# A change to a kernel

A Trainium2 kernel in Tile. Each change is traced through the code before it is run; then its result is given, and at the end why.

## The inputs

From the reference program:

~~~python
D_MODEL = 1024
BATCH = 1
SEQ = 1024
DEPTH = 1
DEC_BATCH = 8
DEC_SEQ = 16
PAST_LEN = 512
CHUNK = 64
BAND_CHUNKS = 8
WINDOW = BAND_CHUNKS * CHUNK
ATT_HEADS = 16
ATT_HEAD_DIM = 64
ATT_WIDTH = ATT_HEADS * ATT_HEAD_DIM
MAX_REL = 256
SSD_WIDTH = 2 * D_MODEL
SSD_HEAD_DIM = 64
SSD_HEADS = SSD_WIDTH // SSD_HEAD_DIM
SSD_GROUPS = 4
SSD_STATE = 128
CONV_WIDTH = 4
CONV_CH = SSD_WIDTH + 2 * SSD_GROUPS * SSD_STATE
N_BRANCH = 2
EPS = 1e-6
IN_SIZES = (ATT_WIDTH, ATT_WIDTH, ATT_WIDTH, ATT_WIDTH, SSD_WIDTH, CONV_CH, SSD_HEADS, N_BRANCH * D_MODEL)
IN_DIM = sum(IN_SIZES)
IN_SPLITS = tuple(int(v) for v in np.cumsum(IN_SIZES)[:-1])
kernel_name = "hybrid_chunkband_ssd_streaming_step"
_drawn_inputs = setup_inputs
def setup_inputs(seed: int = 0) -> dict:
    key = jax.random.key(seed)
    ks = jax.random.split(key, 32)
    f32 = jnp.float32
    rows = min(WINDOW, PAST_LEN)
    nrm = lambda k, shp, sc: jax.random.normal(k, shp, f32) * sc
    dt0 = jnp.exp(jax.random.uniform(ks[20], (DEPTH, SSD_HEADS), f32, np.log(1e-3), np.log(1e-1)))
    return {
        "x_prompt": nrm(ks[0], (BATCH, SEQ, D_MODEL), 1.0),
        "x_sample": nrm(ks[1], (DEC_BATCH, DEC_SEQ, D_MODEL), 1.0),
        "c_prompt": nrm(ks[2], (BATCH, D_MODEL), 1.0),
        "c_sample": nrm(ks[3], (DEC_BATCH, D_MODEL), 1.0),
        "cache_k": nrm(ks[4], (DEPTH, DEC_BATCH, rows, ATT_HEADS, ATT_HEAD_DIM), 1.0),
        "cache_v": nrm(ks[5], (DEPTH, DEC_BATCH, rows, ATT_HEADS, ATT_HEAD_DIM), 1.0),
        "state_conv": nrm(ks[6], (DEPTH, DEC_BATCH, CONV_WIDTH - 1, CONV_CH), 1.0),
        "state_ssm": nrm(ks[7], (DEPTH, DEC_BATCH, SSD_HEADS, SSD_HEAD_DIM, SSD_STATE), 0.5),
        "norm_g": 1.0 + nrm(ks[8], (DEPTH, D_MODEL), 0.02),
        "w_ada": nrm(ks[9], (DEPTH, D_MODEL, 3 * D_MODEL), 0.5 * D_MODEL ** -0.5),
        "b_ada": nrm(ks[10], (DEPTH, 3 * D_MODEL), 0.01),
        "w_in": nrm(ks[11], (DEPTH, D_MODEL, IN_DIM), D_MODEL ** -0.5),
        "q_norm_g": 1.0 + nrm(ks[12], (DEPTH, ATT_HEAD_DIM), 0.02),
        "k_norm_g": 1.0 + nrm(ks[13], (DEPTH, ATT_HEAD_DIM), 0.02),
        "rel_bias": nrm(ks[14], (DEPTH, ATT_HEADS, 2 * MAX_REL + 1), 0.1),
        "w_att_proj": nrm(ks[15], (DEPTH, ATT_WIDTH, D_MODEL), ATT_WIDTH ** -0.5),
        "conv_w": nrm(ks[16], (DEPTH, CONV_WIDTH, CONV_CH), CONV_WIDTH ** -0.5),
        "conv_b": nrm(ks[17], (DEPTH, CONV_CH), 0.01),
        "dt_bias": dt0 + jnp.log(-jnp.expm1(-dt0)),
        "a_log": jnp.log(jax.random.uniform(ks[18], (DEPTH, SSD_HEADS), f32, 1.0, 16.0)),
        "d_skip": 1.0 + nrm(ks[19], (DEPTH, SSD_HEADS), 0.1),
        "ssd_norm_g": 1.0 + nrm(ks[21], (DEPTH, SSD_WIDTH), 0.02),
        "w_ssd_proj": nrm(ks[22], (DEPTH, SSD_WIDTH, D_MODEL), SSD_WIDTH ** -0.5),
        "w_out": nrm(ks[23], (DEPTH, D_MODEL, D_MODEL), D_MODEL ** -0.5),
    }
def setup_inputs(seed=0):
    import zlib
    import numpy as np
    out = dict(_drawn_inputs(seed))
    spreads = {}
    factors = {'cache_k': 8.0,
     'cache_v': 7.56,
     'q_norm_g': 8.0,
     'k_norm_g': 2.81,
     'rel_bias': 8.0,
     'conv_b': 3.789,
     'd_skip': 4.985,
     'ssd_norm_g': 8.0}
    for name, (base, spread) in spreads.items():
        noise = np.random.default_rng([zlib.crc32(name.encode()), seed]).standard_normal(out[name].shape)
        drawn = base * np.exp(spread * noise) if base else spread * noise
        out[name] = __import__('jax').numpy.asarray(drawn.astype(out[name].dtype))
    for name, factor in factors.items():
        out[name] = (out[name] * factor).astype(out[name].dtype)
    return out
~~~

## The kernel

This version passes the check below. Parts that the changes do not touch are left out, as marked.

~~~python
from contextlib import ExitStack
import concourse.bass as bass
import concourse.tile as tile
from concourse import mybir
from concourse._compat import with_exitstack
F32 = mybir.dt.float32
F32R = mybir.dt.float32r
AF = mybir.ActivationFunctionType
ALU = mybir.AluOpType
P = 128
D = 1024
KT = D // P
NP = 1024
NB = 8
NS = 16
NT = NP + NB * NS
G3 = NT // 3
NH = 16
HD = 64
NU = NH // 2
NPAIR = 16
NG = 4
PPG = NPAIR // NG
NCV = 24
HALO = 3
RW = HALO + NP + NB * (HALO + NS)
EPS = 1e-6
AHEAD = 2
GATED = (0, 1, 2, 4, 5, 6, 8, 9, 10, 13)
BIG = -1e30
COLS = 53184
QCOLS = 1024
VCOLS = 6 * 1024
RCOLS = 16 * NT + 5 * 1024 + 32
FCOLS = COLS - RCOLS - QCOLS - VCOLS
NQ = 3 * P
NQL = NQ + 32
C_ID, C_U, C_UB, C_ONE, C_BLK, C_BM, C_SEL, C_S4, C_PAR = 0, 128, 256, 384, 512, 640, 648, 680, 712
NCONST = 714
PARAMS = [("norm_g", KT), ("b_ada", 24), ("conv_w", NCV * 4), ("conv_b", NCV), ("qk_g", 2), ("dskip", NPAIR),
          ("ssd_g", NPAIR), ("dt_bias", 32), ("a_log", 32)]
NPAR = sum(w for _, w in PARAMS)
class NoSlot(Exception):
    pass
class Arena:
    def __init__(self, base, cols):
        self.base = base
        self.cols = cols
        self.live = {}
        self.freed = []
        self.tags = {}
        self.clock = 0
        self.now = [0.0]
    def set_layout(self, start, spec):
        slots = {}
        at = start
        for tag, n, size in spec:
            slots[tag] = []
            for _ in range(n):
                slots[tag].append((at, size))
                at += size
        assert at <= self.cols, at
        return slots
    def alloc(self, slots, tag, cols, cold=None):
        best = None
        for at, size in slots[tag]:
            assert cols <= size, (tag, cols, size)
            if any(a < at + size and at < a + s for a, s in self.live.items()):
                continue
# ... lines 70 to 81 left out
        _, at, size = best
        self.live[at] = size
        self.tags[at] = tag
        return at
    def release(self, at):
        size = self.live.pop(at)
        self.clock += 1
        self.freed = [x for x in self.freed if not (at <= x[0] and x[0] + x[1] <= at + size)]
        self.freed.append((at, size, self.clock, self.tags[at], self.now[0]))
class Buf:
    def __init__(self, arena, at, cols):
        self.arena, self.at, self.cols = arena, at, cols
        v = arena.base[:, at:at + cols]
        if v.dtype == F32R:
            self.r, self.ap = v, v.bitcast(F32)
        else:
            self.ap = v
    def free(self):
        self.arena.release(self.at)
@with_exitstack
def trunk_kernel(ctx: ExitStack, tc: tile.TileContext, h):
    nc = tc.nc
    sb = ctx.enter_context(tc.tile_pool(name="sb", bufs=1))
    psd = ctx.enter_context(tc.tile_pool(name="psd", bufs=2, space=bass.MemoryType.PSUM))
    psg = ctx.enter_context(tc.tile_pool(name="psg", bufs=4, space=bass.MemoryType.PSUM))
    pss = ctx.enter_context(tc.tile_pool(name="pss", bufs=1, space=bass.MemoryType.PSUM))
    drp = ctx.enter_context(tc.tile_pool(name="drp", bufs=1, space=bass.MemoryType.DRAM))
    base = sb.tile([P, FCOLS], F32, name="arena")
    arena = Arena(base, FCOLS)
    rbase = sb.tile([P, RCOLS], F32R, name="rarena")
    rarena = Arena(rbase, RCOLS)
    class Part:
        def __init__(self, name, cols, side):
            self.name, self.cols, self.side = name, cols, side
            self.arena, self.pool = Arena(None, cols), None
        def phase(self, name, dtype):
            assert not self.arena.live
            self.close()
            with tc.using_default_side(self.side):
                self.pool = tc.tile_pool(name=f"{self.name}_{name}", bufs=1)
                self.arena.base = self.pool.__enter__().tile([P, self.cols], dtype, name=f"{self.name}a_{name}")
        def close(self):
            if self.pool is not None:
                self.pool.__exit__(None, None, None)
    qpart, vpart = Part("q", QCOLS, "left"), Part("v", VCOLS, "right")
# ... lines 127 to 130 left out
    uid = [0]
    def nm(s):
        uid[0] += 1
        return f"{s}{uid[0]}"
    def pg(cols=512):
        return psg.tile([P, 512], F32, tag="g", name=nm("g"))[:, :cols]
    fixed = [0]
    def fix(cols):
        a = fixed[0]
        fixed[0] += cols
        return base[:, a:a + cols]
    cst = fix(NCONST)
    cpar = fix(NPAR)
    par, at = {}, 0
# ... lines 145 to 168 left out
    XW = 3 * 288 + 2 * 256
    L_RAW = arena.set_layout(fixed[0], [("raw", 2, 1024)])
    L_ATT = arena.set_layout(Z0, [("Q", 1, 16 * P), ("T", 5, NT), ("S", 10, 640), ("U", 2, 640), ("K", 4, 512), ("q", 1, 256), ("d", 1, 256),
                                  ("k", 1, 128), ("p", 1, 128), ("n", 2, 36 + 3 * 16), ("t", 6, 14)])
    L_ATT["Z"] = L_ATT["T"][2:]
    L_SSD = arena.set_layout(Z0, [("X", 1, XW), ("R", 2, 1184), ("t", 8, 36), ("x2", 1, 256), ("pad", 1, 320), ("T", 9, NT), ("Y", 1, 1184), ("H", 1, 1024),
                                  ("g", 3, G3), ("x", 1, 256)])
    L_SSD["x"] += L_SSD.pop("x2")
    L_HEAD = dict(L_SSD, T=[x for x in L_SSD["T"] if x[0] + x[1] <= Z0 + 7 * NT])
    L_START = arena.set_layout(Z0, [("T", 11, NT), ("ada", 5, 1024), ("e", 2, 256)])
    L_TAIL = arena.set_layout(Z0, [("T", 15, NT)])
    L_SM = arena.set_layout(Z0 + 15 * NT, [("e", 2, 384)])
    L_H = rarena.set_layout(H0, [("h", 16, NT)])
    L_W = rarena.set_layout(W0, [("w", 4, 1024)])
    L_WA = rarena.set_layout(W0, [("w", 2, 1024)])
    L_QR = rarena.set_layout(W0 + 2 * 1024, [("q", 3, 1024)])
    L_Q = qarena.set_layout(0, [("q", 1, 1024)])
    L_W3 = varena.set_layout(0, [("w", 2, 3 * 1024)])
    L_W7 = varena.set_layout(0, [("w", 2, 7 * NQL)])
    L_QS = qarena.set_layout(0, [("ada", 1, 1024)])
    L_VA = varena.set_layout(0, [("ada", 6, 1024)])
    L_VT = varena.set_layout(0, [("T", 5, 1184)])
    v_open = [False]
    def alloc(lay, tag, cols, cold=None):
        if lay is L_Q:
            try:
                return alloc(L_QR, tag, cols)
            except NoSlot:
                pass
        if lay is L_SSD and tag == "H":
            try:
                return Buf(qarena, qarena.alloc(L_QS, "ada", cols), cols)
            except NoSlot:
                pass
        if lay is L_Q or lay is L_QS:
            return Buf(qarena, qarena.alloc(lay, tag, cols), cols)
        if lay is L_W3 or lay is L_W7 or lay is L_VT or lay is L_VA:
            return Buf(varena, varena.alloc(lay, tag, cols), cols)
        if lay is L_H or lay is L_W or lay is L_WA or lay is L_QR:
            return Buf(rarena, rarena.alloc(lay, tag, cols, cold), cols)
        if (lay is L_SSD or lay is L_HEAD or lay is L_TAIL) and tag == "T" or lay is L_HEAD and tag == "Y":
            if v_open[0]:
                try:
                    return alloc(L_VT, "T", cols)
                except NoSlot:
                    pass
        return Buf(arena, arena.alloc(lay, tag, cols), cols)
    q_phase("start", F32)
    v_phase("start", F32)
    blocked = [""]
    def walloc(lay, tag, cols):
        while True:
            try:
                return alloc(lay, tag, cols)
            except NoSlot as x:
                blocked[0] = str(x)
                yield None
# ... lines 226 to 234 left out
    att_d = drp.tile([NU, P, NT], F32, name="att_d")
    y_d = drp.tile([NPAIR, P, NT], F32, name="y_d")
    acs_d = drp.tile([32, NT], F32, name="acs_d")
    eacs_d = drp.tile([32, NT], F32, name="eacs_d")
    gate_d = drp.tile([16, P, NT], F32, name="gate_d")
    def rsqrt_small(v):
        late(nc.gpsimd.memset(v[2], -0.5))
        nc.gpsimd.tensor_tensor(v[1], v[0], v[2], ALU.pow)
        for _ in range(2):
            nc.gpsimd.tensor_tensor(v[2], v[1], v[1], ALU.mult)
            nc.gpsimd.tensor_tensor(v[2], v[2], v[0], ALU.mult)
            nc.gpsimd.tensor_scalar(v[2], v[2], -0.5, 1.5, ALU.mult, ALU.add)
            nc.gpsimd.tensor_tensor(v[1], v[1], v[2], ALU.mult)
# ... lines 248 to 251 left out
    def job(*raw):
        jobs.append([len(parts) + i for i in range(len(raw))])
        parts.extend(raw)
    def w_ahead():
        while not hold[0] and loaded[0] < len(parts) and len(wraw) < 2:
            b = alloc(L_RAW, "raw", 1024)
            x = parts[loaded[0]]
            dma(b.ap[:, :x.shape[1]], x)
            wraw[loaded[0]] = b
            loaded[0] += 1
    def w_split(i, keep=lambda x: x, cold=None):
        n = len(jobs[i])
        if n == 4:
            return w_split_last(i, keep)
        if i not in wsplit:
            lay = L_W3 if n == 3 else L_WA if 0 < i < jobs_att[0] else L_W
            hi = alloc(lay, "w", n * 1024, cold)
# ... lines 269 to 275 left out
        w_ahead()
        b = wraw.pop(jobs[i][j])
        c = slice(j * 1024, (j + 1) * 1024)
        keep(nc.scalar.activation(hi.r[:, c], b.ap, AF.Copy))
# ... lines 280 to 283 left out
    def w_split_last(i, keep):
        n = NQL
        if i not in wsplit:
            hi = alloc(L_W7, "w", 7 * n)
            wsplit[i] = [hi, alloc(L_W7, "w", 7 * n), 0]
# ... lines 289 to 292 left out
        w_ahead()
        b = wraw.pop(jobs[i][j])
        pieces = [(hi.r, hi.ap, lo.r, 2 * j * n, 0, 2 * n if j < 3 else n)]
        if j == 3:
            pieces.append((row.r, row.ap, row.r[:, n:], 0, n, n))
        for h_, f_, l_, o, r, w in pieces:
            keep(nc.scalar.activation(h_[:, o:o + w], b.ap[:, r:r + w], AF.Copy))
            keep(nc.vector.tensor_tensor(l_[:, o:o + w], b.ap[:, r:r + w], f_[:, o:o + w], ALU.subtract))
        b.free()
        wsplit[i][2] = j + 1
        w_ahead()
    def w_left(i):
        return i < len(jobs) and (i not in wsplit or wsplit[i][2] < len(jobs[i]))
    def get_w(i):
        while w_left(i):
            w_split(i)
        return wsplit[i][:2]
    def w_wait(i):
        while w_left(i):
            try:
                w_split(i)
            except NoSlot as x:
                blocked[0] = str(x)
                yield None
        return wsplit[i][:2]
    def w_next(i, keep=lambda x: x):
        if w_left(i + 1):
            try:
                w_split(i + 1, keep, "q")
            except NoSlot:
                pass
    def w_done(i):
        hi, lo = wsplit.pop(i)[:2]
        if i not in handed:
            hi.free()
            lo.free()
    handed = set()
    def w_over(i, k):
        c = {3: slice(0, 512), 5: slice(512, 768), 7: slice(768, 1024)}[k]
        if k == 3:
            w_next(i)
            if i + 1 >= len(jobs) or i + 1 in wsplit or len(jobs[i]) > 1 or len(jobs[i + 1]) > 1 or jobs[i + 1][0] not in wraw:
                return
            handed.add(i)
            wsplit[i + 1] = wsplit[i][:2] + [1]
        elif i not in handed:
            return
        hi, lo, _ = wsplit[i + 1]
        b = wraw[jobs[i + 1][0]]
        nc.scalar.activation(hi.r[:, c], b.ap[:, c], AF.Copy)
        nc.vector.tensor_tensor(lo.r[:, c], b.ap[:, c], hi.ap[:, c], ALU.subtract)
        if k == 7:
            wraw.pop(jobs[i + 1][0]).free()
            w_ahead()
    widx = [0]
    att_left = [2 * NU]
    job(h["wall"][0])
    for u in range(NU - 1):
        job(*(h["wall"][1 + 4 * u + i] for i in range(3)))
        job(h["wall"][4 + 4 * u])
    job(*(h["wlast"][i] for i in range(4)))
    jobs_att = [len(jobs)]
    for x in [h["wall"][i] for i in range(29, 85)] + [h["watt"][i] for i in range(8)] + [h["wssd"][i] for i in range(16)] \
            + [h["wout"][i] for i in range(8)]:
        job(x)
    def dense(ops, evict, nk=KT, outs=1, last=False, wide=False, order=(0, 1, 2), other=False):
        i = widx[0]
        widx[0] += 1
        hi, lo = yield from w_wait(i)
        if len(jobs[min(i + 1, len(jobs) - 1)]) > 3:
            w_next(i)
        def mm(ps, o, g, k, parts=(0, 1)):
            tok = slice(g * G3, (g + 1) * G3)
            wc = slice((k * outs + o) * P, (k * outs + o + 1) * P)
            kh, kl = ops[k]
            if 0 in parts:
                nc.tensor.matmul(ps, hi.r[:, wc], kh.r[:, tok], start=k == 0, stop=False)
                nc.tensor.matmul(ps, hi.r[:, wc], kl.r[:, tok], start=False, stop=False)
            if 1 in parts:
                nc.tensor.matmul(ps, lo.r[:, wc], kh.r[:, tok], start=False, stop=k == nk - 1)
        for o in range(outs):
            if wide or (last and o == outs - 1):
                if wide or other:
                    acc = [pg(G3) for _ in range(3)]
                else:
                    sp = pss.tile([P, 2, 512], F32, tag="s", name=nm("s"))
                    acc = [psd.tile([P, G3], F32, tag="d", name=nm("d")) for _ in range(2)] + [sp[:, 0, :G3]]
                for k in range(nk):
                    while len(ops) <= k:
                        blocked[0] = "operand"
                        yield None
                    for g in range(3):
                        mm(acc[g], o, g, k)
                        if k == nk - 1:
                            yield from evict(o, g, slice(g * G3, (g + 1) * G3), acc[g]) or ()
                        yield 3 * 162.5
                    if last and o == outs - 1:
                        for x in ops[k]:
                            x.free()
                    if k == 2 and o == 0:
                        w_next(i)
                continue
            for g in order:
                if g == 2 and att_left[0] == 0:
                    ps = pg(G3)
                else:
                    ps = psd.tile([P, G3], F32, tag="d", name=nm("d"))
                for k in range(nk):
                    while len(ops) <= k:
                        blocked[0] = "operand"
                        yield None
                    mm(ps, o, g, k)
                    if nk == KT and g == order[-1] and k in (3, 5, 7):
                        w_over(i, k)
                    yield 3 * 162.5
                yield from evict(o, g, slice(g * G3, (g + 1) * G3), ps) or ()
                if o == 0 and (g == 0 or len(jobs[min(i + 1, len(jobs) - 1)]) > 1):
                    w_next(i)
        w_done(i)
    def dense_tok(evict):
        i = widx[0]
        widx[0] += 1
        hi, lo = yield from w_wait(i)
        n = NQ if len(jobs[i]) == 3 else NQL
        for t in range(9):
            ps = pg(n) if i == 1 and t == 2 else psd.tile([P, n], F32, tag="d", name=nm("d"))
            tok = slice(t * P, (t + 1) * P)
            ks = [7, 0, 1, 2, 3, 4, 5, 6] if n == NQL and t == 8 else range(KT)
            for j, k in enumerate(ks):
                if n == NQL and k == 7:
                    row = wsplit[i][3]
                    wh, wl = row.r[:, :n], row.r[:, n:2 * n]
                else:
                    wh, wl = hi.r[:, k * n:(k + 1) * n], lo.r[:, k * n:(k + 1) * n]
                kh, kl = hops[k]
                nc.tensor.matmul(ps, kh.r[:, tok], wh, start=j == 0, stop=False)
                nc.tensor.matmul(ps, kh.r[:, tok], wl, start=False, stop=False)
                nc.tensor.matmul(ps, kl.r[:, tok], wh, start=False, stop=j == KT - 1)
                yield 3 * 173.0 * n / NQ
                if n == NQL and t == 8 and k == 7:
                    row.free()
                    w_next(i, late)
            yield from evict(t, ps)
            if t in (2, 4, 6):
                w_next(i, late)
        w_done(i)
    ct_ = alloc(L_START, "e", 256)
    dma(ct_.ap, h["cT"])
    xs_in = []
    for k in range(KT):
        b = alloc(L_START, "T", NT)
        dma(b.ap, h["xT"][k])
        xs_in.append(b)
    dma(cst, h["const"])
    dma(cpar, h["par"])
    wada = []
    def ada_load(k):
        ws = [alloc(L_VA if 2 < k < 6 else L_QS if (k, i) == (2, 1) else L_START, "ada", 1024) for i in range(2)]
        for i, w in enumerate(ws):
            dma(w.ap, h["wada1"][k][:, i * 1024:(i + 1) * 1024])
        wada.append(ws)
    ada_load(0)
    w01 = [alloc(L_W, "w", 1024) for _ in range(2)]
    wsplit[0] = w01 + [1]
    hold[0] = True
    wraw[0] = alloc(L_RAW, "raw", 1024)
    dma(wraw[0].ap, parts[0])
    loaded[0] = 1
    for k in range(1, 6):
        ada_load(k)
# ... lines 463 to 473 left out
    s3 = silc.rearrange("p (j b) -> p j b", b=32)
    groups = [slice(g * G3, (g + 1) * G3) for g in range(3)]
    NO = 48
    acc = alloc(L_START, "T", NT)
    sq = [alloc(L_START, "T", NT) for _ in range(2)]
    pa = pg(9 * NO)
    pf = pg()
    late(nc.scalar.activation(acc.ap, xs_in[0].ap, AF.Square))
    for k in range(1, KT):
        s_ = sq[k % 2]
        for tok in groups if k == KT - 1 else (slice(0, NT),):
            late(nc.scalar.activation(s_.ap[:, tok], xs_in[k].ap[:, tok], AF.Square))
            late(nc.vector.tensor_tensor(acc.ap[:, tok], acc.ap[:, tok], s_.ap[:, tok], ALU.add))
        x = xs_in[k].ap
        for o in (() if k < 2 else (0, 512) if k == KT - 1 else (0,)):
            late(nc.tensor.matmul(pf, x[:, :P], x[:, o:o + 512], start=True, stop=True))
    for j in range(9):
        late(nc.tensor.matmul(pa[:, j * NO:(j + 1) * NO], acc.ap[:, j * P:(j + 1) * P], ones[:, :NO], start=True, stop=True))
    pa = pa.rearrange("p (j c) -> p j c", c=NO)[:, :, 0]
    def mod_cols(ps, w, width, late=late):
        for k in range(KT):
            j = k % 4
            c, o = divmod(k, KT // len(w))
            o *= width
            late(nc.tensor.matmul(ps[32 * j:32 * j + 32, :], s3[:, k, :], w[c].ap[:, o:o + width], start=k < 4, stop=k >= 4,
                                  tile_position=(0, 32 * j)))
    def mod_sum(p2, me, js, late=late):
        for i, j in enumerate(js):
            late(nc.tensor.matmul(p2[:, 9 * i:9 * i + 9], me[:, i * P:(i + 1) * P], sel4, start=True, stop=True))
    def mod_bias(p2, js, late=late):
        for i, j in enumerate(js):
            late(nc.vector.tensor_scalar(m3[:, j, :], p2[:, 9 * i:9 * i + 9], par["b_ada"][:, j:j + 1], None, ALU.add))
    ms, mp, p2s = {}, {}, {}
    def mod_a(k, copy=True):
        w = wada[k]
        ps = mp[k] = pg(256)
        ms[k] = alloc(L_START, "e", 256)
        mod_cols(ps, w, 256)
        for x in w:
            x.free()
        if copy:
            mod_copy(k)
    def mod_copy(k):
        late(nc.scalar.activation(ms[k].ap, mp.pop(k), AF.Copy))
    def mod_b(k):
        p2 = p2s[k] = pg(18)
        me = ms.pop(k)
        mod_sum(p2, me.ap, (k, 8 + k))
        me.free()
    def mod_c(k):
        p2 = p2s.pop(k)
        late(nc.scalar.activation(m3[:, k, :], p2[:, :9], AF.Identity, bias=par["b_ada"][:, k:k + 1]))
        late(nc.scalar.activation(a3[:, k, :], p2[:, 9:18], AF.Identity, scale=par["norm_g"][:, k:k + 1],
                                  bias=par["b_ada"][:, 8 + k:9 + k]))
    def samples(x):
        return x.ap[:, NP:].rearrange("p (b q) -> p b q", q=NS)
    def norm_x(k):
        x = xs_in[k]
        late(nc.vector.tensor_tensor(x.ap, x.ap, rbc.ap, ALU.mult))
    ht = {}
    def h_samples(k):
        x, t = xs_in[k], alloc(L_START, "T", NT)
        ht[k] = t
        ts_ = samples(t)
        late(nc.vector.tensor_tensor(ts_, samples(x), a3[:, k, 1:].unsqueeze(2).to_broadcast([P, NB, NS]), ALU.mult))
        late(nc.vector.tensor_tensor(ts_, ts_, m3[:, k, 1:].unsqueeze(2).to_broadcast([P, NB, NS]), ALU.add))
    def h_hi(k, c):
        late(nc.scalar.activation(hhi[k].r[:, c], xs_in[k].ap[:, c], AF.Identity, scale=a3[:, k, 0:1], bias=m3[:, k, 0:1]))
    def h_rest(k):
        x, t = xs_in[k], ht[k]
        late(nc.scalar.activation(t.ap[:, :NP], x.ap[:, :NP], AF.Identity, scale=a3[:, k, 0:1], bias=m3[:, k, 0:1]))
        x.free()
    def h_smp(k):
        late(nc.scalar.activation(hhi[k].r[:, NP:], ht[k].ap[:, NP:], AF.Copy))
    def h_low(k):
        late(nc.vector.tensor_tensor(hlo[k].r, ht[k].ap, hhi[k].ap, ALU.subtract))
    first = []
    def z_mm(k, wpart, hop, gs=(0, 1, 2)):
        for g in gs:
            late(nc.tensor.matmul(first[g], w01[wpart].r[:, k * P:(k + 1) * P], hop[k].r[:, groups[g]],
                                  start=k == 0 and wpart == 0 and hop is hhi, stop=k == KT - 1 and hop is hlo))
    v = [sq[1].ap[:, i * 9:(i + 1) * 9] for i in range(4)]
    def w01_high(c):
        late(nc.scalar.activation(w01[0].r[:, c], wraw[0].ap[:, c], AF.Copy))
    def w01_low(c):
        late(nc.vector.tensor_tensor(w01[1].r[:, c], wraw[0].ap[:, c], w01[0].ap[:, c], ALU.subtract))
# ... lines 560 to 570 left out
    rp = [psd.tile([P, G3], F32, tag="d", name=nm("d")) for _ in range(2)] + [pg(G3)]
    for g, tok in enumerate(groups):
# ... lines 573 to 582 left out
        if g < 2:
            w01_high(slice(256 + 384 * g, 640 + 384 * g))
    acc.free()
    sq[1].free()
    h_samples(0)
    norm_x(1)
    h_smp(0)
    sp = pss.tile([P, 2, 512], F32, tag="s", name=nm("s"))
    first.extend([sp[:, 0, :G3], sp[:, 1, :G3], pg(G3)])
    def w_high(j):
        late(nc.scalar.activation(wsplit[1][0].r[:, j * 1024:(j + 1) * 1024], wraw[1 + j].ap, AF.Copy))
    def w_low2(j):
        hi, lo, _ = wsplit[1]
        b = wraw.pop(1 + j)
        c = slice(j * 1024, (j + 1) * 1024)
        late(nc.vector.tensor_tensor(lo.r[:, c], b.ap, hi.ap[:, c], ALU.subtract))
        b.free()
    for k in range(KT):
        if k == 0:
# ... lines 602 to 616 left out
            w01_low(slice(256, 1024))
            wraw.pop(0).free()
            z_mm(0, 1, hhi)
            mod_b(2)
# ... lines 621 to 630 left out
        else:
# ... lines 632 to 652 left out
            z_mm(k, 0, hlo)
        ht.pop(k).free()
        if k == 0:
            mod_a(3, False)
# ... lines 657 to 670 left out
    def ev_z(z, keep=lambda x: x):
        def ev(o, g, tok, ps):
            keep(nc.scalar.activation(z.ap[:, tok], ps, AF.Tanh, scale=0.5))
            keep(nc.vector.scalar_tensor_tensor(z.ap[:, tok], z.ap[:, tok], 1.0, ps, ALU.add, ALU.mult))
        return ev
# ... lines 676 to 679 left out
    def ready(cond):
        while not cond():
            yield -1.0
    def until(t):
        while clock[0] < t:
            yield -1.0
    def pause(t):
        yield from until(clock[0] + t)
    def stored(*bufs):
        def wait():
            yield from pause(9000)
            for b in bufs:
                b.free()
        urgent.append(wait())
    def step(lst):
        for g in list(lst):
            try:
                c = next(g)
            except StopIteration:
                lst.remove(g)
                return True
            if c is not None and c >= 0:
                clock[0] += c
                credit[0] -= c
                return True
        return False
    def run(items):
        idle = 0
        for dgen, up, pp, ratio in items:
            urgent.extend(up)
            paced.extend(pp)
            while True:
                while step(urgent) or (credit[0] > 0 and step(paced)):
# ... lines 713 to 715 left out
                except StopIteration:
                    break
                if c is not None:
                    clock[0] += c
                    credit[0] = min(max(credit[0], -1000.0) + c * ratio, 2500.0)
# ... lines 721 to 734 left out
    def token_sums(w32, rows, s, dst):
        ps = pg(G3)
        for g in range(3):
            nc.tensor.matmul(ps[32 * g:32 * g + 32, :], w32, s.ap[:, g * G3:(g + 1) * G3], start=True, stop=True,
                             tile_position=(0, 32 * g))
        nc.scalar.activation(s.ap[:96, :G3], ps[:96, :], AF.Copy)
        yield 1280
        for g in range(3):
            dma(dst[:, g * G3:(g + 1) * G3], s.ap[32 * g:32 * g + rows, :G3])
        s.free()
    def rsqrt_dram(d0, d1, nrow, width, b):
        n = nrow * 9
        v = [b.ap[:, i * n:(i + 1) * n] for i in range(3)]
        yield from pause(2300)
        dma(v[0], d0.rearrange("a b -> (a b)").rearrange("(p j) -> p j", p=P))
        nc.gpsimd.tensor_scalar(v[0], v[0], 1.0 / width, EPS, ALU.mult, ALU.add)
        rsqrt_small(v)
        yield from pause(6500 + 220 * n)
        dma(d1.rearrange("a b -> (a b)").rearrange("(p j) -> p j", p=P), v[1])
        b.free()
        yield from pause(2300)
    sfree = [0.0]
    dts = {}
    def ev_first():
        yield from pause(9500)
        for g in (2, 0, 1):
            yield from pause(2500)
            ev_z(z_first, late)(0, g, groups[g], first[g])
    urgent.append(ev_first())
    zs = {0: z_first}
    def attention(u):
# ... lines 766 to 768 left out
        def dense_gen():
# ... lines 770 to 775 left out
            def ev(t, ps):
                while t == 8 and "turned" not in st:
                    blocked[0] = "q and k of the first tokens"
                    yield None
# ... lines 780 to 797 left out
        def prelude():
            bias = []
            for i, (t0, n) in enumerate(((0, 4), (4, 4), (8, 1))):
# ... lines 801 to 822 left out
                if i < 2:
                    tok = slice(t0 * P, (t0 + n) * P)
                    for j, (hi, lo) in enumerate(((qh, ql), (kh, kl))):
                        g = par["qk_g"][:, j:j + 1]
                        ps = pg()
                        for s in range(n):
                            o = o0 + (2 * s + j) * P
# ... lines 830 to 837 left out
                else:
# ... lines 839 to 841 left out
                    yield from pause(600)
                    ps = pg(2 * P)
                    for j in range(2):
                        nc.tensor.transpose(ps[:, j * P:(j + 1) * P], qk.ap[:, j * P:(j + 1) * P], ident)
# ... lines 846 to 863 left out
        def done():
            st["left"] -= 1
            att_left[0] -= 1
            if st["left"] == 0:
                dma(att_d[u], st["z"].ap)
                for n in ("z", "v"):
                    st[n].free()
        def exps(p, sm_, e):
            nc.scalar.activation(p, p, AF.Exp, bias=sm_[:, 4 + e:5 + e], scale=-1.0, accum_out=sm_[:, 6 + e:7 + e])
            nc.vector.reciprocal(sm_[:, 8 + e:9 + e], sm_[:, 6 + e:7 + e])
            nc.vector.tensor_scalar(p, p, sm_[:, 8 + e:9 + e], None, ALU.mult)
        def negated(p, least, ps, bap):
            late(nc.vector.tensor_tensor_reduce(p, ps, bap, -1.0, 3.0e38, ALU.add, ALU.min, least))
        def transposed(p, pt, nt):
            for j in range(0, nt, 4):
                n = min(4, nt - j)
                ps = pg()
                for s in range(n):
                    nc.tensor.transpose(ps[:, s * P:(s + 1) * P], p[:, (j + s) * P:(j + s + 1) * P], ident)
                if j == 0:
                    nc.scalar.activation(pt[:, j * P:(j + n) * P], ps[:, :n * P], AF.Copy)
                else:
                    nc.vector.tensor_copy(pt[:, j * P:(j + n) * P], ps[:, :n * P])
        def prompt():
# ... lines 888 to 892 left out
            def weigh(js, po):
# ... lines 894 to 903 left out
                for j in js:
                    for x, _ in place.pop(j):
                        if not any(x is y for q in place.values() for y, _ in q):
                            x.free()
                return cost
            ROUNDS = (
# ... lines 910 to 915 left out
            for pieces, js, ts in ROUNDS:
# ... lines 917 to 927 left out
                if js:
                    po = pg(len(js) * P)
                    cost += weigh(js, po)
                for m in sorted({x[0] for x in pieces}):
                    if m not in place:
                        at = {0: 4 * P, 2: 2 * P}.get(m, 0)
                        if m in (2, 3):
                            place[m] = [(x, at) for x, _ in place[3 - m]]
                        else:
                            place[m] = []
                            for e in range(2):
                                place[m].append(((yield from walloc(lay, "S", 640)), at))
                    if m not in mins:
                        mins[m] = yield from walloc(lay, "t", 14)
                if pieces:
                    ps = pss.tile([P, 2, 512], F32, tag="s", name=nm("s"))
                    banks = [[ps[:, e, :] for e in range(2)], [pg() for _ in range(2)]]
                for m, c, w, k, o in pieces:
                    qs = slice(m * P, m * P + P)
# ... lines 947 to 957 left out
                for m, c, w, k, o in pieces:
# ... lines 959 to 966 left out
                    if c + w == n * P:
                        if w < n * P:
                            nc.vector.tensor_tensor(sm_[:, 4:6], sm_[:, 0:2], sm_[:, 2:4], ALU.min)
                        for e in range(2):
                            x, at = place[m][e]
                            exps(x.ap[:, at:at + n * P], sm_, e)
                        mins.pop(m).free()
                        probs[m] = t
                        if m == 7:
# ... lines 976 to 979 left out
        def sample():
# ... lines 981 to 985 left out
            for bg in range(2):
# ... lines 987 to 997 left out
                ps = pss.tile([P, 2, 512], F32, tag="s", name=nm("s"))
# ... lines 999 to 1023 left out
                yield from pause(1800)
                po = pg(P)
                for j in range(5):
                    for i in range(4):
# ... lines 1028 to 1036 left out
                yield from pause(700)
                pt2 = pg(P)
                nc.tensor.transpose(pt2, os_.ap, ident)
                os_.free()
# ... lines 1041 to 1052 left out
    def conv_gen(i, lay, res):
# ... lines 1054 to 1060 left out
        def ev(o, g, tok, ps):
            if g < 2:
                nc.scalar.activation(r.ap[:, HALO + g * G3:HALO + (g + 1) * G3], ps, AF.Copy)
            else:
                n = NP - 2 * G3
                nc.scalar.activation(r.ap[:, HALO + 2 * G3:HALO + NP], ps[:, :n], AF.Copy)
                nc.scalar.activation(rs[:, :, HALO:], ps[:, n:].rearrange("p (b c) -> p b c", c=NS), AF.Copy)
        yield from dense(hops, ev)
# ... lines 1069 to 1094 left out
    def dt_gen():
# ... lines 1096 to 1101 left out
        nc.vector.tensor_tensor(c3(x), c3(dts["raw"].ap[:, :288]), b3(par["dt_bias"]), ALU.add)
        dts.pop("raw").free()
        yield 1000
        nc.scalar.activation(a, x, AF.Abs)
# ... lines 1106 to 1121 left out
        yield from pause(2500)
        pa = pg()
        nc.tensor.matmul(pa[:, :256], upper, x[:, :256], start=True, stop=True)
        nc.tensor.matmul(pa[:, 256:288], upperb, x[:, 256:], start=True, stop=True)
        nc.scalar.activation(acs, pa[:, :288], AF.Copy)
        pe = pg()
        nc.tensor.matmul(pe[:, :256], ones, x[:, :256], start=True, stop=True)
        nc.tensor.matmul(pe[:, 256:288], blk, x[:, 256:], start=True, stop=True)
# ... lines 1130 to 1138 left out
        nc.vector.tensor_tensor(dtw, dt, y, ALU.mult)
        pm = pg()
        nc.tensor.matmul(pm[:, :256], ones, a[:, :256], start=True, stop=True)
        nc.scalar.activation(decs, pm[:, :256], AF.Exp)
        yield 430
        for j in range(3):
            pt = pg()
            n = min(4, 9 - 4 * j)
            for s in range(n):
# ... lines 1148 to 1159 left out
    def gate_dense(**how):
        i = ngate[0]
        ngate[0] += 1
        def ev(o, g, tok, ps):
            t = yield from walloc(L_SSD, "g", G3)
            nc.scalar.activation(t.ap, ps, AF.Tanh, scale=0.5)
            store(gate_d[i][:, tok], t.ap)
            stored(t)
        yield from dense(hops, ev, **how)
    grp = {}
    def group_dense(g, lay):
        res = grp[g] = {"b": [], "c": [], "sq": None}
        yield from conv_gen(16 + g, lay, res["b"])
        yield from conv_gen(20 + g, lay, res["c"])
    def group_lat(g):
# ... lines 1175 to 1182 left out
        for j in range(3):
            n = min(4, 9 - 4 * j)
            c = slice(4 * j * P, (4 * j + n) * P)
            pt = pg()
            for s in range(n):
                t0 = (4 * j + s) * P
                nc.tensor.transpose(pt[:, s * P:(s + 1) * P], bt.ap[:, t0:t0 + P], ident)
            nc.scalar.activation(tok.ap[:, c], pt[:, :n * P], AF.Copy)
            yield 107 * n
            pc = pg()
            for s in range(n):
                t0 = (4 * j + s) * P
# ... lines 1195 to 1202 left out
    def ssd(p):
# ... lines 1204 to 1212 left out
        def dense_gen():
            res = st["x"] = []
            lay = L_SSD if p else L_HEAD
            while p > AHEAD and not ssd_all[p - AHEAD]:
                blocked[0] = "pairs ahead"
                yield None
# ... lines 1219 to 1222 left out
            def evz(o, g_, tok, ps):
                nc.scalar.activation(z.ap[:, tok], ps, AF.Tanh, scale=0.5)
                nc.vector.scalar_tensor_tensor(z.ap[:, tok], z.ap[:, tok], 1.0, ps, ALU.add, ALU.mult)
# ... lines 1226 to 1231 left out
        def prelude():
# ... lines 1233 to 1241 left out
            for e in range(2):
                dma(eb.ap[e * HD:(e + 1) * HD], eacs_d[hds[e]:hds[e] + 1].to_broadcast([HD, NT]))
            h0 = yield from walloc(lay, "H", NP)
            dma(h0.ap, h["h0"][p])
            yield from pause(7000)
            for e in range(2):
# ... lines 1248 to 1256 left out
                yield from pause(1000)
            st["me"] = me, eb, h0, clock[0] + 1500
        def main():
            yield from ready(lambda: ssd_all[p] and "z" in st and "cbm" in grp[g] and "t" in dts and st["x"])
# ... lines 1261 to 1270 left out
            for j in range(3):
                n = min(4, 9 - 4 * j)
                c = slice(4 * j * P, (4 * j + n) * P)
                ps = pg()
                for s in range(n):
                    t0 = (4 * j + s) * P
# ... lines 1277 to 1282 left out
            yield from ready(lambda: "me" in st)
            me, eb, h0, tm = st["me"]
            ssd_all[p + 1] = True
            xm = yield from walloc(lay, "x", 2 * P)
# ... lines 1287 to 1289 left out
            for j in range(2):
                ps = pg()
                for s in range(4):
                    c = 4 * j + s
                    nc.tensor.matmul(ps[:, s * P:(s + 1) * P], tokb.ap[:, c * P:(c + 1) * P], xw.ap[:, c * P:(c + 1) * P],
                                     start=True, stop=True)
                for s in range(4):
                    c = 4 * j + s
                    if c == 0:
                        nc.scalar.activation(hst.ap[:, 0:P], ps[:, 0:P], AF.Copy)
                        continue
                    for e in range(2):
                        o = c * P + e * HD
                        nc.vector.scalar_tensor_tensor(
                            hst.ap[:, o:o + HD], hst.ap[:, o - P:o - P + HD], e4[:, c, 2 * p + e:2 * p + e + 1],
                            ps[:, s * P + e * HD:s * P + e * HD + HD], ALU.mult, ALU.add)
                yield 4 * 213
                yield from pause(900)
            store(h["out_hp"][p], hst.ap[:, 7 * P:])
            yield from pause(1200)
            yield from until(tm)
            py = []
            for j in range(3):
                n = min(4, 9 - 4 * j)
                ps = pg()
                for s in range(n):
                    c = 4 * j + s
                    cs = slice(c * P, (c + 1) * P)
                    for e in range(2):
                        he = slice(e * HD, (e + 1) * HD)
                        nc.tensor.matmul(ps[he, s * P:(s + 1) * P], xd.ap[:, c * P + e * HD:c * P + e * HD + HD], me[e].ap[:, cs],
                                         start=True, stop=True)
                py.append(ps)
            for b in range(NB):
                for e in range(2):
                    he = slice(e * HD, (e + 1) * HD)
                    o = b * P + e * HD
                    late(nc.tensor.matmul(py[2][he, P + b * NS:P + (b + 1) * NS], h0.ap[:, o:o + HD],
                                          ct.ap[:, NP + b * NS:NP + (b + 1) * NS], start=True, stop=True))
            yield 3500
            for j in range(3):
                n = min(4, 9 - 4 * j)
                c = slice(4 * j * P, (4 * j + n) * P)
                nc.vector.scalar_tensor_tensor(x.ap[:, c], x.ap[:, c], par["dskip"][:, p:p + 1], py[j][:, :n * P], ALU.mult, ALU.add)
                s0 = 1 if j == 0 else 0
                c2 = slice((4 * j + s0) * P, (4 * j + n) * P)
                if j < 2:
                    p2 = pg()
                    for s in range(s0, n):
                        k = 4 * j + s
                        nc.tensor.matmul(p2[:, s * P:(s + 1) * P], hst.ap[:, (k - 1) * P:k * P], ct.ap[:, k * P:(k + 1) * P],
                                         start=True, stop=True)
                    v = p2[:, s0 * P:]
                else:
                    v = py[2][:, P:2 * P]
                nc.vector.tensor_tensor(eb.ap[:, c2], eb.ap[:, c2], v, ALU.mult)
                nc.vector.tensor_tensor(x.ap[:, c2], x.ap[:, c2], eb.ap[:, c2], ALU.add)
                yield 213 * n
            for t in me + [eb, xd]:
                t.free()
            stored(hst)
            h4 = h0.ap.rearrange("p (b e d) -> p b e d", e=2, d=HD)
            nc.vector.scalar_tensor_tensor(x.ap, x.ap, 0.5, z.ap, ALU.mult, ALU.mult)
            yield from pause(800)
            nc.vector.tensor_tensor(h4, h4, s4[:, :, 2 * p:2 * p + 2].unsqueeze(3).to_broadcast([P, NB, 2, HD]), ALU.mult)
            yield from pause(1800)
            store(y_d[p], x.ap)
            nc.scalar.activation(z.ap, x.ap, AF.Square)
            stored(x)
            yield from pause(2000)
            sp = pss.tile([P, 2, 512], F32, tag="s", name=nm("s"))[:, :, :2 * P]
            pq = [sp[:, 0], sp[:, 1], pg(2 * P), pg(2 * P)]
            for r in range(4):
                rw = slice(32 * r, 32 * r + 32)
                nc.tensor.matmul(pq[r], tokb.ap[rw, NP:], xm.ap[rw], start=True, stop=True)
            xm.free()
            yield 440
            hp = h0.ap[:, :4 * P].rearrange("p (j c) -> p j c", c=2 * P)
            nc.vector.tensor_tensor(hp, hp, sp, ALU.add)
            for r in (2, 3):
                c = slice(2 * r * P, 2 * (r + 1) * P)
                nc.vector.tensor_tensor(h0.ap[:, c], h0.ap[:, c], pq[r], ALU.add)
            xw.free()
            if res["sq"] is None:
                res["sq"] = z
            else:
                nc.vector.tensor_tensor(res["sq"].ap, res["sq"].ap, z.ap, ALU.add)
                z.free()
            yield from pause(1200)
            store(h["out_hs"][p], h0.ap)
            stored(h0)
            if p % PPG == PPG - 1:
                s = res["sq"]
                for t in (tokb, res["cbm"], res["ct"]):
                    t.free()
                yield from pause(4500)
                r0 = drp.tile([1, NT], F32, name=nm("ya"))
                r1 = res["r"] = drp.tile([1, NT], F32, name=nm("yb"))
                yield from token_sums(ones[:, :32], 1, s, r0)
                yield from rsqrt_dram(r0, r1, 1, 512, nb)
                if p == NPAIR - 1:
                    dts["x"].free()
        return dense_gen(), [prelude()], [main()], 0.5
    gates = []
    def gates_dense():
        n = 16 - len(GATED)
        for i in range(n):
            yield from gate_dense(last=i == n - 1)
    def split(t, ops):
        hi = yield from walloc(L_H, "h", NT)
        lo = yield from walloc(L_H, "h", NT)
        nc.scalar.activation(hi.r, t.ap, AF.Copy)
        yield from pause(900)
        nc.vector.tensor_tensor(lo.r, t.ap, hi.ap, ALU.subtract)
        t.free()
        ops.append((hi, lo))
    att_ops, out_ops = [], []
    ssd_ops = [[] for _ in range(NG)]
    def att_prep():
        yield from ready(lambda: ssd_all[NPAIR])
        for u in range(NU):
            t = yield from walloc(L_TAIL, "T", NT)
            dma(t.ap, att_d[u])
            yield from pause(3000)
            urgent.append(split(t, att_ops))
    def gate_loads():
        yield from ready(lambda: len(att_ops) >= NU - 1)
        for i in range(16):
            t = yield from walloc(L_TAIL, "T", NT)
            dma(t.ap, gate_d[i])
            gates.append(t)
            yield from pause(5000 if i < 2 else 10500)
    def ssd_prep(g):
        yield from ready(lambda: len(ssd_ops[g - 1]) == PPG if g else len(att_ops) == NU)
        rb = yield from walloc(L_TAIL, "T", NT)
        dma(rb.ap, grp[g]["r"].to_broadcast([P, NT]))
        ts = []
        for j in range(PPG + 1):
            if j < PPG:
                t = yield from walloc(L_TAIL, "T", NT)
                dma(t.ap, y_d[g * PPG + j])
                ts.append(t)
                yield from pause(4500 if g else 11000)
            if j:
                p, t = g * PPG + j - 1, ts[j - 1]
# ... lines 1435 to 1438 left out
    def att_dense():
        for c in range(8):
            def ev(o, g, tok, ps, c=c):
                while len(gates) <= c:
                    blocked[0] = "gates"
                    yield None
                x = gates[c].ap[:, tok]
                nc.vector.scalar_tensor_tensor(x, x, 1.0, ps, ALU.add, ALU.mult)
            yield from dense(att_ops, ev, last=c == 7, wide=c == 0, other=True)
    def ssd_dense(g):
        for cp in range(4):
            def ev(o, g_, tok, ps, cp=cp):
                c = 2 * cp + o
                t = alloc(L_SM, "e", G3)
                nc.vector.scalar_tensor_tensor(t.ap, gates[8 + c].ap[:, tok], 1.0, ps, ALU.add, ALU.mult)
                nc.vector.tensor_tensor(gates[c].ap[:, tok], gates[c].ap[:, tok], t.ap, ALU.add)
                t.free()
                if g == NG - 1 and g_ == 2:
                    gates[8 + c].free()
                    urgent.append(split(gates[c], out_ops))
# ... lines 1459 to 1462 left out
    def mod_gate():
        yield from ready(lambda: len(gates) >= 2)
        for i in range(2):
# ... lines 1466 to 1471 left out
            yield from pause(6000)
            ps, p2 = pg(), pg(36)
            mod_cols(ps, ws, 512)
            me = ws[0].ap[:, :512]
# ... lines 1476 to 1488 left out
    def out_dense():
        for c in range(8):
            x = yield from walloc(L_TAIL, "T", NT)
            dma(x.ap, h["xT"][c])
            def ev(o, g, tok, ps, c=c, x=x):
                n = G3 if g < 2 else NP - 2 * G3
                a = g * G3
                nc.vector.scalar_tensor_tensor(x.ap[:, a:a + n], ps[:, :n], m3[:, 16 + c, 0:1], x.ap[:, a:a + n], ALU.mult, ALU.add)
                if g == 2:
# ... lines 1498 to 1509 left out
    def head_dense():
        yield from group_dense(0, L_HEAD)
# ... lines 1512 to 1524 left out
def kernel(**inputs):
# ... lines 1526 to 1530 left out
    def lay(a):
        return np.ascontiguousarray(a)
    def kblock(w, c0, n):
        kt = w.shape[0] // P
        return w[:, c0:c0 + n].reshape(kt, P, n).transpose(1, 0, 2).reshape(P, kt * n)
    def cmaj(v):
        return v.reshape(-1, P).T
# ... lines 1538 to 1547 left out
        .reshape(KT, P, 256).transpose(1, 0, 2).reshape(P, 2048) for k in range(KT)]))
# ... lines 1549 to 1580 left out
    ar["qk_g"] = lay(np.stack([np.tile(f["q_norm_g"][0], 2), np.tile(f["k_norm_g"][0], 2)], 1))
# ... lines 1582 to 1609 left out
    ar["dt_bias"] = lay(np.tile(f["dt_bias"][0][None], (P, 1)))
    ar["a_log"] = lay(np.tile(f["a_log"][0][None], (P, 1)))
    s0 = f["state_ssm"][0].reshape(NB, NPAIR, P, P)
    ar["h0"] = lay(s0.transpose(1, 3, 0, 2).reshape(NPAIR, P, NB * P))
    const = np.zeros((P, NCONST), f32)
    i = np.arange(P)
    const[:, C_ID:C_ID + P] = np.eye(P)
    const[:, C_U:C_U + P] = i[:, None] <= i[None, :]
    same = (i[:, None] // NS) == (i[None, :] // NS)
# ... lines 1619 to 1625 left out
    ar["const"] = const
    ar["par"] = lay(np.concatenate([ar.pop(n) for n, _ in PARAMS], 1))
    nc = bacc.Bacc("TRN2", target_bir_lowering=False, num_devices=1)
    h, arrays = {}, {}
    for n, a in ar.items():
        arrays[f"in_{n}_dram"] = a
        h[n] = nc.dram_tensor(f"in_{n}_dram", a.shape, mybir.dt.from_np(a.dtype), kind="ExternalInput").ap()
    outs = {"out_y": (KT, P, NT), "out_k": (NU, P, 640), "out_v": (NU, P, 640), "out_conv": (NCV, P, 9 * HALO),
            "out_hp": (NPAIR, P, P), "out_hs": (NPAIR, P, NB * P)}
    for n, s in outs.items():
        h[n] = nc.dram_tensor(f"{n}_dram", s, F32, kind="ExternalOutput").ap()
    with tile.TileContext(nc, schedule_with_timeline_sim=True) as tc:
        trunk_kernel(tc, h)
    r = run_bass_kernel_spmd(nc, [arrays], core_ids=[0]).results[0]
# ... lines 1640 to 1649 left out
    co = r["out_conv_dram"].reshape(NCV, P, 9, HALO).transpose(2, 3, 0, 1).reshape(9, HALO, NCV * P)
    hp = r["out_hp_dram"].transpose(0, 2, 1)
    hs = r["out_hs_dram"].reshape(NPAIR, P, NB, P).transpose(2, 0, 3, 1)
    return (yp, ys, kv[0][0], kv[1][0], lay(co[:1]).reshape(1, 1, HALO, NCV * P), lay(hp).reshape(1, 1, 32, HD, P),
            kv[0][1], kv[1][1], lay(co[1:]).reshape(1, NB, HALO, NCV * P), lay(hs).reshape(1, NB, 32, HD, P))
~~~

## The check

Each version is built for the chip and then run in the instruction-level simulator with its race detector on. The run must end, and the outputs must be finite and agree with the reference within bounds. A version can fail by a data race, a semaphore race, a deadlock, NaN or inf, wrong values, a read of memory that it has not written, or a refusal by the build. The simulator fills memory that was never written with NaN and refuses most reads of bytes that still belong to an earlier tile. Tile gives a tile its slot at its first write; tiles of one tag take their slots in the order in which the code first writes them, while other ready work may be reordered; a deadlock over slots is found when the kernel is built. The race detector takes semaphore waits and drains, with what follows from them, as order. Queue order serves between TensorE's matmuls and transposes, except in the row-tile case below; on another engine it does not order a compute instruction's write after an earlier compute instruction's read, whatever the distance. It also counts as data races, when nothing orders them, two engines on one PSUM bank and 32-partition quadrant, reads included; two matmuls from different row tiles of one tiling mode into one bank and quadrant; and two Pool instructions in which different Q7 cores both read or both write the same 16 partitions, the cores being counted from each operand's start partition. A wait on an engine's compute instruction covers its earlier compute instructions. Most reads of SBUF or PSUM bytes last written under another tensor's name are refused, padding included.

## Change 1, to the kernel above

~~~diff
--- before.py
+++ after.py
@@ -355,6 +355,13 @@
     for x in [h["wall"][i] for i in range(29, 85)] + [h["watt"][i] for i in range(8)] + [h["wssd"][i] for i in range(16)] \
             + [h["wout"][i] for i in range(8)]:
         job(x)
+    pair = []
+    def half_pair(cols):
+        if not pair:
+            sp = pss.tile([P, 2, 512], F32, tag="s", name=nm("s"))
+            pair.extend(sp[:, e, :] for e in range(2))
+        pair.append(pair.pop(0))
+        return pair[-1][:, :cols]
     def dense(ops, evict, nk=KT, outs=1, last=False, wide=False, order=(0, 1, 2), other=False):
         i = widx[0]
         widx[0] += 1
@@ -375,8 +382,7 @@
                 if wide or other:
                     acc = [pg(G3) for _ in range(3)]
                 else:
-                    sp = pss.tile([P, 2, 512], F32, tag="s", name=nm("s"))
-                    acc = [psd.tile([P, G3], F32, tag="d", name=nm("d")) for _ in range(2)] + [sp[:, 0, :G3]]
+                    acc = [psd.tile([P, G3], F32, tag="d", name=nm("d")) for _ in range(2)] + [half_pair(G3)]
                 for k in range(nk):
                     while len(ops) <= k:
                         blocked[0] = "operand"
@@ -394,7 +400,7 @@
                 continue
             for g in order:
                 if g == 2 and att_left[0] == 0:
-                    ps = pg(G3)
+                    ps = half_pair(G3)
                 else:
                     ps = psd.tile([P, G3], F32, tag="d", name=nm("d"))
                 for k in range(nk):
@@ -1357,16 +1363,13 @@
             nc.scalar.activation(z.ap, x.ap, AF.Square)
             stored(x)
             yield from pause(2000)
-            sp = pss.tile([P, 2, 512], F32, tag="s", name=nm("s"))[:, :, :2 * P]
-            pq = [sp[:, 0], sp[:, 1], pg(2 * P), pg(2 * P)]
+            pq = [pg(2 * P) for _ in range(3)] + [half_pair(2 * P)]
             for r in range(4):
                 rw = slice(32 * r, 32 * r + 32)
                 nc.tensor.matmul(pq[r], tokb.ap[rw, NP:], xm.ap[rw], start=True, stop=True)
             xm.free()
             yield 440
-            hp = h0.ap[:, :4 * P].rearrange("p (j c) -> p j c", c=2 * P)
-            nc.vector.tensor_tensor(hp, hp, sp, ALU.add)
-            for r in (2, 3):
+            for r in range(4):
                 c = slice(2 * r * P, 2 * (r + 1) * P)
                 nc.vector.tensor_tensor(h0.ap[:, c], h0.ap[:, c], pq[r], ALU.add)
             xw.free()
~~~

### Trace

1. The diff, hunk by hunk.
 - `half_pair(cols)`: the first call makes one `pss` tile `[P, 2, 512]`, tag "s", and keeps its two halves in `pair`. Each call rotates the list and returns one half, cut to `cols`.
 - `dense`, `last` branch: the third accumulator is `half_pair(G3)` instead of half 0 of a fresh "s" tile.
 - `dense`, ordinary branch: with `g == 2 and att_left[0] == 0`, `ps` comes from `half_pair(G3)` instead of `pg(G3)`.
 - `main` of `ssd`: `pq` is three `pg(2 * P)` plus `half_pair(2 * P)`. Formerly it was two halves of a fresh "s" tile plus two `pg`.
 - `main`: the joint add over `hp` goes, and the loop covers `r` 0 to 3.

2. Shapes and banks. G3 = 1152 / 3 = 384 columns, 1536 bytes, within a 2 KiB bank. One half is 512 fp32, exactly one bank, so the halves lie in separate banks. `sp[:, e, :]` is `[P, 512]`; cut to 384 or 256 it stays two-dimensional. PSUM totals do not grow: psd 2, psg 4 and pss 2 banks make 8.

3. The rotation. `pair` starts as [h0, h1]. Call 1 pops h0, appends it and returns it; call 2 returns h1; call 3 returns h0. `pair.extend` runs only while the list is empty, and the list never has fewer than two entries after a call. So one tile serves from the first call to the end of the kernel.

4. Can another "s" tile follow the pair? The tag has `bufs=1`; a later "s" tile would wait for the pair's release, which follows all its accessors. The printed makers left are the start (`sp` for `first`), `prompt` and `sample`. The start precedes everything. The g == 2 call requires `att_left[0] == 0`, a counter that starts at `2 * NU` = 16 and that `done()` decrements, two per unit by its name and `st["left"]`. That call site therefore waits for attention's end.

5. The call in `main` has no such guard of its own. Does `main(0)` reach it before attention ends? It waits for `ssd_all[p]`, `"z" in st`, `"cbm" in grp[g]` and `"t" in dts`. Group 0 alone asks for convolution denses in `conv_gen`, each 3 * 8 * 487.5 = 11700 on the clock, and then `main` runs its own long series of pauses. L_SSD and L_ATT also overlap in the arena, where `alloc` refuses any slot under a live buffer. Call order in `head_dense` and the attention tail are partly left out, so this is strongly suggested rather than proven. The `last` call, in `gates_dense`, frees the operands `hops` and so comes after every dense that needs them.

6. Can a half be handed out while its earlier use is open? Take a g == 2 group on h0: 8 steps of 487.5 make 3900 on the clock, then the evict. A `main` in that time takes h1; its read comes one `yield 440` later. The next `g == 2` call is about 11700 after the first, and takes h0, which is evicted. Trouble needs two further calls within one open use.

7. Can two `main` generators both call in 3900? `ssd_all[p + 1] = True` lets pair p+1 begin while p is running. Yet p+1 still has its states, `pause(900)` twice, `pause(1200)`, 3500 of matmuls, y products and pauses of 800, 1800 and 2000 before `pq`. Its denses (at least one convolution and one z) take at least about 23400 per pair. Spacing is several times the window.

8. The `last` branch holds its half longer: 8 * 3 * 487.5 = 11700. With `n = 16 - len(GATED)` = 6 gates, the last gate starts about 58500 after the first, when the last pair's denses are done. Two `pq` calls from different pairs would have to fall into that stretch; the backlog would have to be two pairs deep. The printed pacing makes that improbable. The order in `run` is partly left out, so this margin is not exact.

9. What of `main` suspended at `yield 440` by lack of credit? Credit is floored at -1000 before the credit is added, at ratio 0.5, so a few thousand of dense time suffices to resume. One dense call may land in between, on the other half; two `g == 2` calls, before the last gate, would need over 11700. The pending `pq[3]` stays intact.

10. Reuse within the tile across engines: matmul into a half, read by VectorE or ScalarE, matmul again. All these accesses name one tile, so dependency tracking orders the next write after the reads, and same-bank pairs of engines are serialized. The Trainium skill's PSUM page says a `start` matmul clears bits over the whole bank in the quadrants written; the other half is another bank, so an open group there is untouched.

11. Row tiles. `pq[r]` uses rows 32r to 32r+31, four row tiles that run concurrently, and the PSUM page demands separate banks. `pq[0..2]` are three distinct psg slots and `pq[3]` is a pss half: four banks. Whichever half it is, `pq[3]` always uses row tile 96, and the full-height matmuls on that half before and after are separated from it by an evicting read. The reuse of a psg slot waits for the VectorE read of the earlier tile.

12. Slots of psg. At `pq`, `main` takes three instead of two; py's three tiles have all their readers traced earlier. Three fit in four slots, a fourth tile from another generator too, and a fifth waits at most for a VectorE add whose inputs are already traced. Meanwhile g == 2 no longer takes a psg slot, so a long accumulation leaves that pool. `half_pair` has no yield, and the yields around it are unchanged, so the trace order of generators is as before. With `wide` at att_dense, three `acc` tiles are held while operands arrive; the old code already asked two psg slots of a `main` in such an overlap, one more than remained free, so a third adds waiting in a spot already full rather than a new kind of cycle.

13. The adds. Formerly `hp` covered columns 0 to 511 with `sp` [P, 2, 256]; now r = 0 covers 0 to 255, r = 1 covers 256 to 511, r = 2 and 3 up to 1023. Same columns, one PSUM input per VectorE instruction, in-place on SBUF with identical ranges. `xm.free()` and `xw.free()` keep their places.

14. Weighing. The arithmetic is unchanged, banks are separate and ownership is a single live tile. The riskiest access is `half_pair(2 * P)` in `main`, with no guard of its own against a later "s" tile or against a third call; `"cbm" in grp[g]`, `while p > AHEAD` and the clock spacing put it after attention and apart from other calls. The forecast is a pass, with a residual risk of a slot deadlock or of an overwritten half.

Verdict before the run: it passes the check (chance of passing: 77 in 100).

### Result

The version passed the check. It also gave the right result on a Trainium2 chip.

## Why change 1 passed

A near version deadlocked:

~~~text
DeadlockException: Deadlock detected!
Tile s913_14932 (needed by I-14942, InstMatmult from kernel.py::376) is waiting for a slot of tag 's' of pool 'pss' (bufs=1); all of that tag's slots are held by s572_7947.
If the tiles on a line above must be live at the same time, raise bufs= for their tag or give some of them another tag.
  line 1641, in kernel: with tile.TileContext(nc, schedule_with_timeline_sim=True) as tc:
~~~

From that version to this one:

~~~diff
--- before.py
+++ after.py
@@ -383,6 +383,5 @@
                     acc = [pg(G3) for _ in range(3)]
                 else:
-                    sp = pss.tile([P, 2, 512], F32, tag="s", name=nm("s"))
-                    acc = [psd.tile([P, G3], F32, tag="d", name=nm("d")) for _ in range(2)] + [sp[:, 0, :G3]]
+                    acc = [psd.tile([P, G3], F32, tag="d", name=nm("d")) for _ in range(2)] + [half_pair(G3)]
                 for k in range(nk):
                     while len(ops) <= k:
~~~

The place most easily broken is the single slot of tag `s` (`pss`, `bufs=1`). `half_pair` makes one tile, and later `g == 2` groups keep using it, so it is released only after its last accessor. Any fresh `s` tile first written in between cannot get a slot until that release, and if a later user of the pair depends on the fresh tile, neither can go on.

The near version left such a tile in `dense`'s `last` branch: `sp = pss.tile([P, 2, 512], F32, tag="s", name=nm("s"))`, reached by the last gate of `gates_dense`. Its message says `s913_14932`, needed by a matmul, waits while `s572_7947` holds the slot; the earlier-numbered holder is likely the pair. The cycle probably closes because `att_dense`, which comes later, uses the pair, while its operands come from `split` into the 16 `h` slots that the last gate frees by `x.free()` only after its matmuls. The message does not name that link.

The passing line, `[half_pair(G3)]`, takes a half of the tile already live, so no second `s` tile is asked for. The other printed makers are the start, which comes before the pair, and `prompt` and `sample`, which steps 4 and 5 place before it from partly left-out code. The rule, that a slot is freed only after all accessors, comes from how Tile releases tiles; the message shows its effect.

The trace in hindsight. Step 4 decided it: it asked whether another `s` tile can follow the pair, and listed the makers left. It did not say that the converted `last` branch would itself have been such a maker; the near version shows that. The numbers recount: 8 × 487.5 = 3900, 24 × 487.5 = 11700, 5 × 11700 = 58500, eight PSUM banks.

Steps 4, 5 and 8 leaned on left-out parts (`prompt`, `sample`, `run`, the order of generators). Step 7 took the denses per pair from a partly left-out `dense_gen`, and step 12's closing on the `psg` slots was argued, not traced. The pass settles the doubts over a slot cycle and an overwritten half, for this schedule; the chip run also gave right values.

To carry over. When a change makes one tile of a `bufs=1` tag live on through many uses, list every other maker of that tag and check that none is first written between the long tile's first and last access.
